# A change to a kernel

A Trainium2 kernel in raw Bass. Each change is traced through the code before it is run; then its result is given, and at the end why.

## The inputs

From the reference program:

~~~python
D_MODEL = 1024
BATCH = 1
SEQ = 512
DEPTH = 2
N_MEM = 256
D_FF = 2816
EPS = 1e-6
ROPE_THETA = 10000.0
GLA_HEADS = 4
GLA_DK = 64
GLA_DV = 128
GLA_RANK = 16
GLA_TAU = 16.0
GLA_CHUNK = 64
GLA_WIDTH = GLA_HEADS * GLA_DV
S5_GROUP = 16
S5_WIDTH = D_MODEL - GLA_WIDTH
S5_GROUPS = S5_WIDTH // S5_GROUP
S5_STATE = 64
S5_DT_MIN = 0.001
S5_DT_MAX = 0.1
ATT_HEADS = 8
ATT_KV_HEADS = 2
ATT_HEAD_DIM = D_MODEL // ATT_HEADS
IDX_HEADS = 8
IDX_DIM = 64
TOPK_MAX = 256
Q_BLOCK = 128
XA_HEADS = 4
XA_HEAD_DIM = D_MODEL // XA_HEADS
N_EVEN = (DEPTH + 1) // 2
N_ODD = DEPTH // 2
EV_SIZES = (GLA_HEADS * GLA_DK, GLA_HEADS * GLA_DK, GLA_WIDTH, GLA_WIDTH, GLA_RANK, S5_WIDTH)
OD_SIZES = (ATT_HEADS * ATT_HEAD_DIM, ATT_KV_HEADS * ATT_HEAD_DIM, ATT_KV_HEADS * ATT_HEAD_DIM,
            IDX_HEADS * IDX_DIM, IDX_DIM, IDX_HEADS)
EV_IN = sum(EV_SIZES)
OD_IN = sum(OD_SIZES)
kernel_name = "hybrid_gla_s5_dsa_macaron_memxattn"
~~~

The reference program's inputs, by name, type and shape:

~~~text
x: float32 [1, 512, 1024]
mem: float32 [1, 256, 1024]
positions: int32 [1, 512]
ffn1_norm: float32 [2, 1024]
ffn1_w_gate: float32 [2, 1024, 2816]
ffn1_w_up: float32 [2, 1024, 2816]
ffn1_w_down: float32 [2, 2816, 1024]
mix_norm: float32 [2, 1024]
ev_w_in: float32 [1, 1024, 2064]
ev_w_out: float32 [1, 1024, 1024]
gla_w_alpha: float32 [1, 16, 256]
gla_b_alpha: float32 [1, 256]
gla_norm: float32 [1, 128]
s5_lambda_re: float32 [1, 32, 64]
s5_lambda_im: float32 [1, 32, 64]
s5_log_dt: float32 [1, 32]
s5_B_re: float32 [1, 32, 64, 16]
s5_B_im: float32 [1, 32, 64, 16]
s5_C_re: float32 [1, 32, 16, 64]
s5_C_im: float32 [1, 32, 16, 64]
s5_D: float32 [1, 32, 16]
s5_w_glu: float32 [1, 512, 512]
s5_b_glu: float32 [1, 512]
od_w_in: float32 [1, 1024, 2120]
od_w_out: float32 [1, 1024, 1024]
xa_norm: float32 [2, 1024]
mem_norm: float32 [1024]
xa_wq: float32 [2, 1024, 1024]
xa_wk: float32 [2, 1024, 1024]
xa_wv: float32 [2, 1024, 1024]
xa_wo: float32 [2, 1024, 1024]
ffn2_norm: float32 [2, 1024]
ffn2_w_gate: float32 [2, 1024, 2816]
ffn2_w_up: float32 [2, 1024, 2816]
ffn2_w_down: float32 [2, 2816, 1024]
final_norm: float32 [1024]
~~~

## The kernel

This version passes the check below. Parts that the changes do not touch are left out, as marked.

~~~python
from contextlib import ExitStack
import numpy as np
import concourse.bass as bass
from concourse import mybir
F32 = mybir.dt.float32
F32R = mybir.dt.float32r
I32 = mybir.dt.int32
ALU = mybir.AluOpType
ACT = mybir.ActivationFunctionType
AX = mybir.AxisListType
P = 128
T = 512
D = 1024
KC = D // P
MEM = 256
FF = 2816
FC = FF // P
EPS = 1e-6
BLK = 1024
HALF = BLK // 2
# ... lines 21 to 27 left out
STRIDE = 4
NK = T // STRIDE
# ... lines 30 to 33 left out
TOPK = 128
# ... lines 35 to 37 left out
MASKED = -1.0e30
# ... lines 39 to 42 left out
FFN_AT = [0, 125, 191, 315]
EV_AT, EV_TILES = 66, 13
EV_V_AT = 79
GLA_ORDER = (["k0", "g0", "g1"] + [f"k{t}" for t in range(1, 10)]
             + [name for t in range(6) for name in (f"o{t}", f"k{10 + t}")] + ["o6", "o7"])
# ... lines 48 to 62 stand in the diff
DOWN_FIRST = [5, 6, 7, 0, 1, 2, 3, 4]
# ... lines 64 to 73 left out
def kv_free(l, t):
# ... lines 75 to 78 left out
    return ("kv_out", t - 1) if 2 <= t < 8 else KV_FREE_0.get(t)
TAP_BANKS = [1, 0, 1]
NORM_TO = [0, 1, 1, 1, 0, 1, 1, 1]
# ... lines 82 to 87 stand in the diff
BEFORE = {name: sum(n for _, n in _SPLITS[:i]) for i, (name, _) in enumerate(_SPLITS)}
# ... lines 89 to 91 left out
X_LO_XA = [BEFORE["xa0"], BEFORE["xa1"]]
# ... lines 93 to 99 stand in the diff
V_MEMG = 72
V_GLAN = 80
V_BALPHA = 81
V_D = 83
# ... lines 104 to 110 stand in the diff
A_MEM = 27 * T
# ... lines 112 to 123 left out
A_ODV = OD_TILES * T
A_SC = A_ODV + 2 * T
A_TAB = FC * T
# ... lines 127 to 129 left out
A_PT = 10 * T
A_XP = 8 * T
A_XPT = A_XP + 4 * T
def build_trunk(nc, xT, memT, pos, vecs, w_alpha, s5b, s5bt, s5c, blocks, mats, mask, rows, stream, out):
    with ExitStack() as ctx:
        def sb(name, shape, dt=F32):
            return ctx.enter_context(nc.sbuf_tensor(name, shape, dt))
        sems = {}
        def S(name):
            if name not in sems:
                sems[name] = ctx.enter_context(nc.semaphore(name))
            return sems[name]
        ps = ctx.enter_context(nc.psum_tensor("ps", [P, 8, T], F32))
        h = sb("h", [P, KC, T])
        X = [sb(f"x{i}", [P, KC, 2, T], F32R) for i in range(2)]
        W = sb("w_split", [P, 2, 2, BLK], F32R)
        raw = sb("w_raw", [P, 2, BLK])
        kv = sb("kv", [P, 8 * T])
        ar = sb("arena", [P, ARENA])
        tg = sb("tg", [P, 2, T])
        tu = sb("tu", [P, 2, T])
        sg = sb("sg", [P, 2, T])
        sq = sb("sq", [P, 2, T])
# ... lines 153 to 159 stand in the diff
        powers = sb("powers", [P, 14, 16])
        tiny = sb("tiny", [P, 12, 16])
        col = sb("col", [P, 64])
# ... lines 163 to 170 stand in the diff
        VM = kv[:, 4 * T:8 * T].rearrange("p (t d) -> p t d", t=2)
        hid = ar[:, 0:FC * T].rearrange("p (k t) -> p k t", t=T)
        memX = X[0][:, 4:8, :, :].rearrange("p a b t -> p (a b t)").rearrange(
            "p (k s m) -> p k s m", k=KC, s=2)
        def area(at, n=T):
            return ar[:, at:at + n]
# ... lines 177 to 189 left out
        od_val = area(A_ODV, 2 * T).rearrange("p (t d) -> p t d", t=4)
        def gain(n, k):
            return vec[:, V_GAIN + 8 * n + k:V_GAIN + 8 * n + k + 1]
        split_ready = S("split_ready")
        block = ctx.enter_context(nc.Block())
        @block.sync
        def _(sp):
            def load(b, s, half):
                c = slice(half * HALF, (half + 1) * HALF)
                src = stream[b] if isinstance(b, int) else stream[bass.ds(b, 1)].rearrange("a p n -> p (a n)")
                sp.dma_start(raw[:, s, c], src[:, c]).then_inc(S(f"raw{s}{'ab'[half]}"), 16)
            def reload(b, s, half):
                sp.wait_ge(split_ready if half else S("half_split"), b - 1)
# ... lines 203 to 205 left out
            sp.dma_start(vec[:], vecs).then_inc(S("vec_in"), 16)
# ... lines 207 to 210 left out
            sp.dma_start(mat[:], mats).then_inc(S("mat_in"), 16)
            sp.dma_start(msk[:], mask).then_inc(S("msk_in"), 16)
# ... lines 213 to 255 stand in the diff
                pe.matmul(dst, wh, xh, start=start, stop=False)
                pe.matmul(dst, wh, xl, start=False, stop=False)
                return pe.matmul(dst, wl, xh, start=False, stop=stop)
# ... lines 259 to 262 left out
            def mean_square(n):
                pe.wait_ge(S("sq_added"), 8 * n + 8)
                pe.wait_ge(*((S("ones_set"), 1) if n == 0 else (S("std_ready"), n)))
                pe.matmul(ps[:, SSQ_BANK, :], ones[:], tg[:, 0, :], start=True, stop=True
                          ).then_inc(S("ssq_done"), 1)
            def tile(b, t, x, free=None, beside=None):
                slot, bank = t
                pe.wait_ge(S("half_split"), b + 1)
                if free is not None:
                    pe.wait_ge(*free)
                for k in range(KC):
                    if k == KC // 2:
                        m.then_inc(S("half_done"), 1)
                        pe.wait_ge(split_ready, b + 1)
                    if beside is not None:
                        beside(k)
                    m = tile_k(bank, slot, x, k, k == 0, k == KC - 1)
                m.then_inc(S("block_done"), 1)
            def project(n, at, nt, x, free_sem, free_base, per, waits0, waits1, between=None, beside=None):
# ... lines 282 to 303 left out
                full, first = (nt - 4) // 4, 1
# ... lines 305 to 420 left out
            def values(at, q, width, banks):
                per = BLK // width
                b = at + q
                pe.wait_ge(S("half_split"), b + 1)
                for kk in range(per):
                    if kk == per // 2:
                        m.then_inc(S("half_done"), 1)
                        pe.wait_ge(split_ready, b + 1)
                    k = q * per + kk
                    for tt in range(4):
                        tc = slice(tt * P, (tt + 1) * P)
                        wc = slice(kk * width, (kk + 1) * width)
                        m = mm3(ps[:, banks[tt], 0:width], X[1][:, k, 0, tc], X[1][:, k, 1, tc],
                                W[:, b % 2, 0, wc], W[:, b % 2, 1, wc], k == 0, k == 7)
                m.then_inc(S("block_done"), 1)
# ... lines 436 to 574 left out
            def s5_outputs(q):
# ... lines 576 to 580 left out
                for r in (3, 0, 1, 2):
                    for c in range(2):
                        for jj in range(4):
                            x = sq[:, c, jj * NK:(jj + 1) * NK]
                            at = r * NK
                            w = c_out((r + 1) % 4, c)[:, (4 * q + jj) * 32:(4 * q + jj + 1) * 32]
                            out_r = ps[32 * jj:32 * jj + 32, OUT_BANK, :]
                            if r == 3:
                                m = pe.matmul(out_r[:, at:at + NK], w, x, start=False, stop=False,
                                              skip_group_check=True)
# ... lines 591 to 594 left out
            def glu(half):
                b = GLA_AT[f"g{half}"]
                for n in (2 * half, 2 * half + 1):
                    pe.wait_ge(S("half_split") if n % 2 == 0 else split_ready, b + 1)
# ... lines 599 to 602 left out
                    for k in range(4):
                        if n == 0:
                            pe.wait_ge(S("x_lo"), X_LO_Y + k + 1)
                        c = slice(((n % 2) * 4 + k) * P, ((n % 2) * 4 + k + 1) * P)
# ... lines 607 to 667 stand in the diff
                        m = pe.matmul(ps[:, 2 + j, 0:nk], Pt[4 * g + j][:, qb * P:(qb + 1) * P],
# ... lines 669 to 680 stand in the diff
                            m = pe.transpose(ps[:, 6 + nt % 2, j * P:(j + 1) * P],
# ... lines 682 to 691 stand in the diff
                        m = pe.matmul(ps[:, 0, :], od_val[:, kc, g * P:(g + 1) * P],
                                      area(A_PT + kc * T), start=(kc == 0), stop=(kc == qb))
                    m.then_inc(S("att_o"), 1)
                    fill(1)
            def cross(l, n, waits0, waits1):
                base, at = XQ_BASE[l], XQ_AT[l]
                def scores(hd):
                    pe.wait_ge(S("proj_out"), base + 2 * hd + 2)
                    if hd == 0:
                        pe.wait_ge(S("kv_out"), 12 * (l + 1))
                        pe.wait_ge(S("std_ready"), n + 1)
# ... lines 703 to 734 left out
                    tile(at + t, ((at + t) % 2, BANKS[t % 4]), 1, (S("proj_out"), base + t - 3))
# ... lines 736 to 747 left out
                tile(EV_AT + t, ((EV_AT + t) % 2, EV_BANKS[(t - 4) % 3]), 1, (S("proj_out"), free))
            def even_inputs():
# ... lines 750 to 768 left out
                pe.wait_ge(S("proj_out"), 13)
# ... lines 770 to 774 left out
            kv_at = [0]
# ... lines 776 to 780 left out
            out_proj(0, OUT_CHUNKS, [X_LO_GLU + k + 1 for k in range(4)] + [X_LO_GLA + k + 1 for k in range(4)],
                     [(S("gla_o"), 3)], beside=lambda t: kv_tile(0, 10 + t) if t < 6 else None)
            cross(0, 2, [(S("h_ready"), 14)], [(S("h_ready"), 16)])
            out_proj(1, [(0, k) for k in range(KC)], [X_LO_XA[0] + max(k + 1, 6) for k in range(8)], [])
# ... lines 785 to 791 stand in the diff
                        kv_tile(1, kv_at[0])
                        kv_at[0] += 1
# ... lines 794 to 801 left out
        def _(act):
            def hi(dst, src, count, **kw):
                act.activation(dst, src, ACT.Copy, **kw).then_inc(S("x_hi"), 1)
# ... lines 805 to 834 left out
            def ffn(f, beside=None, behind=None):
                at, xo = FFN_AT[f], 1 - NORM_TO[FFN_NORM[f]]
# ... lines 837 to 898 left out
            def memory(l):
                m = area(A_MEM, 4 * T).rearrange("p (k m) -> p k m", m=MEM)
                act.wait_ge(S(f"mem_in{l}"), 16)
                for k in range(KC):
                    if k >= 2:
                        act.wait_ge(S("mssq_done"), 8 * l + k - 1)
                    act.activation(sq[:, k % 2, 0:MEM], m[:, k, :], ACT.Square).then_inc(S("msq_ready"), 1)
                act.wait_ge(S("mssq_done"), 8 * l + 8)
                act.wait_ge(S("rstd_ready"), [1, 5][l])
                act.activation(std[:, 0:MEM], ps[:, 1, 0:MEM], ACT.Sqrt, bias=epsc[:, 0:1]
                               ).then_inc(S("mstd"), 1)
# ... lines 910 to 915 left out
            def kv_out(l, t):
                act.wait_ge(S("block_done"), kv_block(l, t) + 1)
                if t < 8:
                    act.activation(KT[:, t, :], ps[:, kv_bank(l, t), 0:MEM], ACT.Copy
                                   ).then_inc(S("kv_out"), 1)
                elif t % 2 == 1:
                    quarter = (t - 8) // 2
                    act.activation(VM[:, :, quarter * MEM:(quarter + 1) * MEM],
                                   ps[:, kv_bank(l, t), :].rearrange("p (m d) -> p m d", m=2), ACT.Copy
                                   ).then_inc(S("kv_out"), 1)
# ... lines 926 to 1010 left out
            def s5():
# ... lines 1012 to 1026 left out
                for tt in range(4):
                    act.activation(val[:, tt, :], ps[:, EV_V_BANKS[tt], :], ACT.Copy,
                                   scale=col[:, 16 + tt:17 + tt]).then_inc(S("gla_v"), 1)
            def glu():
                for n in range(4):
                    act.wait_ge(S("half_done") if n % 2 == 0 else S("block_done"), GLA_AT[f"g{n // 2}"] + 1)
                    if n >= 2:
                        act.wait_ge(S("glu_o"), n - 1)
                    act.activation(sg[:, n % 2, :], ps[:, GLU_BANKS[n], :], ACT.Sigmoid,
                                   bias=vec[:, V_BGLU + n:V_BGLU + n + 1]).then_inc(S("glu_sig"), 1)
# ... lines 1037 to 1040 left out
            def tables():
                act.dma_start(area(A_POS + T).bitcast(I32), pos.to_broadcast([P, T])).then_inc(S("pos_in"), 16)
                for i in range(2):
                    act.wait_ge(S("ang"), i + 1)
                    s, c = area(A_TAB + (2 * i + 1) * T), area(A_TAB + 2 * i * T)
                    act.activation(c, s, ACT.Abs).then_inc(S("ang_abs"), 1)
# ... lines 1047 to 1057 stand in the diff
                    pb, c = (A_P if i % 2 == 0 else A_P1), 16 * (i % 2)
                    return [area(pb + j * T)[:, 0:(qb + 1) * P] for j in range(4)], c
                def exps(i):
                    pr, c = rows_of_unit(i)
                    act.wait_ge(S("att_nm"), i + 1)
                    for j in range(4):
                        act.activation(pr[j], pr[j], ACT.Exp, bias=col[:, c + 4 + j:c + 5 + j],
                                       accum_out=col[:, c + 8 + j:c + 9 + j]).then_inc(S("att_e"), 1)
                def normalise(i):
                    pr, c = rows_of_unit(i)
                    act.wait_ge(S("att_e"), 4 * i + 4)
                    act.wait_ge(S("att_r"), i + 1)
# ... lines 1070 to 1090 stand in the diff
                    fill(1)
# ... lines 1092 to 1123 left out
            kv_next = [0]
            def fill(l, n):
                for _ in range(n):
                    if kv_next[0] < 16:
                        kv_out(l, kv_next[0])
                        kv_next[0] += 1
# ... lines 1130 to 1139 left out
            act.dma_start(area(A_MEM, 4 * T).rearrange("p (k m) -> p k m", m=MEM), memT).then_inc(S("mem_in1"), 16)
# ... lines 1141 to 1149 stand in the diff
            norm(7)
# ... lines 1151 to 1157 left out
        def _(dve):
            step = [0]
            def chain(ins):
                step[0] += 1
                ins.then_inc(S("dve_step"), 1)
                dve.wait_ge(S("dve_step"), step[0])
            def lo_of(dst, src, hi_ap, count):
                dve.wait_ge(S("x_hi"), count)
                dve.tensor_tensor(dst, src, hi_ap.bitcast(F32), ALU.subtract).then_inc(S("x_lo"), 1)
# ... lines 1167 to 1211 left out
            def ffn(f, beside=None, behind=None):
                at, xo = FFN_AT[f], 1 - NORM_TO[FFN_NORM[f]]
                def gate(i, s):
# ... lines 1215 to 1223 left out
                    dst = hid[:, j:j + 1, :] if isinstance(i, int) else hid[:, bass.ds(j, 1), :]
# ... lines 1225 to 1250 left out
                def part(d, d4, count):
                    ch = [6, 7, 4, 5][d4]
                    dve.wait_ge(S("x_hi"), count)
# ... lines 1254 to 1260 left out
                for s in range(2):
                    gate(last, s)
                dve.wait_ge(S("hid_done"), FC * (f + 1))
# ... lines 1264 to 1275 stand in the diff
                            part(bass.ds(i * 4 + s, 1), s, i * 4 + (base + s + 1))
                for d in (20, 21):
                    part(slice(d, d + 1), d % 4, base + d + 1)
                if behind is not None:
                    behind()
            def ev_out(t):
                dve.wait_ge(S("block_done"), EV_AT + t + 1)
                if t < 4:
                    dve.tensor_tensor(by_offset(Pt[t]), ps[:, BANKS[t], :].rearrange("p (k s) -> p k s", s=STRIDE),
                                      rstd[:].rearrange("p (k s) -> p k s", s=STRIDE), ALU.mult
                                      ).then_inc(S("proj_out"), 1)
                else:
                    dve.tensor_tensor(Pt[t], ps[:, EV_BANKS[(t - 4) % 3], :], rstd[:], ALU.mult
                                      ).then_inc(S("proj_out"), 1)
            def tile_out(at, t):
                dve.wait_ge(S("block_done"), at + t + 1)
                dve.tensor_tensor(Pt[t], ps[:, BANKS[t % 4], :], rstd[:], ALU.mult).then_inc(S("proj_out"), 1)
# ... lines 1293 to 1297 left out
            def memory(l):
                m = area(A_MEM, 4 * T).rearrange("p (k m) -> p k m", m=MEM)
                dve.wait_ge(S("mstd"), l + 1)
                dve.reciprocal(std[:, MEM:T], std[:, 0:MEM]).then_inc(S("mrstd"), 1)
                dve.wait_ge(S("mrstd"), l + 1)
                for k in range(KC):
                    g = vec[:, V_MEMG + k:V_MEMG + k + 1]
                    dve.scalar_tensor_tensor(m[:, k, :], m[:, k, :], g, std[:, MEM:T], ALU.mult, ALU.mult
                                             ).then_inc(S("mem_n"), 1)
                dve.wait_ge(S("mem_n"), 8 * l + 8)
# ... lines 1308 to 1403 left out
            def by_group(x):
# ... lines 1405 to 1410 stand in the diff
                    for s in range(2):
                        dve.wait_ge(S(f"tab_out{s}"), 32)
                else:
                    dve.wait_ge(S("s5_mul"), 2 * m)
                gr, gi = power(G_POW + 2 * m)
                cr, ci = by_group(area(A_CRAW)), by_group(area(A_CRAW + T))
                er, ei = by_group(c_out(m, 0)), by_group(c_out(m, 1))
                tA, tB = by_group(tu[:, 0, :]), by_group(tu[:, 1, :])
# ... lines 1419 to 1427 stand in the diff
                dve.wait_ge(S("s5_mul"), 8 + 2 * i)
                lr, li = power(L_POW + 2 * (2 - i))
                br, bi = by_group(area(A_BRAW)), by_group(area(A_BRAW + T))
                dr, di = by_group(b_in(i, 0)), by_group(b_in(i, 1))
                tA, tB = by_group(tu[:, 0, :]), by_group(tu[:, 1, :])
# ... lines 1433 to 1441 stand in the diff
                dve.wait_ge(S("cmask_in"), 16)
# ... lines 1443 to 1466 left out
            def gla():
                def state_step(c):
# ... lines 1469 to 1471 left out
                    for p in range(2):
                        src = ps[:, BANKS[c % 2], p * P:(p + 1) * P]
# ... lines 1474 to 1578 left out
            def glu(n):
                dve.wait_ge(S("glu_sig"), n + 1)
                dve.tensor_tensor(Pt[n], Pt[n], sg[:, n % 2, :], ALU.mult).then_inc(S("glu_o"), 1)
# ... lines 1582 to 1586 left out
            def tables():
                dve.wait_ge(S("pos_in"), 16)
                chain(dve.tensor_copy(area(A_POS), area(A_POS + T).bitcast(I32)))
                for i in range(2):
                    x = area(A_TAB + (2 * i + 1) * T)
                    chain(dve.tensor_scalar(x, area(A_POS), vec[:, V_INVA + i:V_INVA + i + 1], None, ALU.mult))
                    reduce_angle(x, area(A_TAB + 2 * i * T))
                    dve.tensor_scalar(x, x, PI_BELOW, -PI_BELOW, ALU.min, ALU.max).then_inc(S("ang"), 1)
# ... lines 1595 to 1616 stand in the diff
            def indexer_weights():
                dve.wait_ge(S("wi_mm"), 1)
                dve.tensor_scalar(col[:, 32:64].rearrange("p (t i) -> p t i", i=8),
# ... lines 1620 to 1622 left out
            def add_logit(i):
                qb, hd = LOGITS[i]
                nk = (qb + 1) * P
                sc, x = area(A_SC + qb * T)[:, 0:nk], ps[:, i % 2, 0:nk]
                w = col[:, 32 + 8 * qb + hd:33 + 8 * qb + hd]
                dve.wait_ge(S("relu"), i + 1)
                if hd == 0:
                    ins = dve.tensor_scalar(sc, x, w, None, ALU.mult)
                else:
                    dve.wait_ge(S("idx_acc"), i)
                    ins = dve.scalar_tensor_tensor(sc, x, w, sc, ALU.mult, ALU.add)
                ins.then_inc(S("idx_acc"), 1)
                if hd == IDX_HEADS - 1:
                    dve.wait_ge(S("idx_acc"), i + 1)
                    chain(dve.tensor_tensor(sc[:, qb * P:nk], sc[:, qb * P:nk], cmask, ALU.add))
# ... lines 1638 to 1644 stand in the diff
                    topk_at[qb] += 1
                    if topk_at[qb] == TOPK // 8:
# ... lines 1647 to 1684 stand in the diff
                    nk = (qb + 1) * P
                    pb, c = (A_P if i % 2 == 0 else A_P1), 16 * (i % 2)
                    return g, qb, nk, c, area(pb, 4 * T).rearrange("p (j n) -> p j n", j=4)[:, :, 0:nk]
                def front(i):
                    g, qb, nk, c, pr = unit(i)
                    bias = area(A_SC + qb * T)[:, 0:nk].unsqueeze(1).to_broadcast([P, 4, nk])
                    dve.wait_ge(S("att_mm"), i + 1)
                    if i >= 2:
                        dve.wait_ge(S("att_tr"), UNIT_TR[i - 2])
# ... lines 1694 to 1699 left out
                def inverse(i):
                    g, qb, nk, c, pr = unit(i)
                    dve.wait_ge(S("att_e"), 4 * i + 4)
                    dve.reciprocal(col[:, c + 12:c + 16], col[:, c + 8:c + 12]).then_inc(S("att_r"), 1)
                def lower(i):
                    g, qb, nk, c, pr = unit(i)
                    dve.wait_ge(S("x_hi"), X_LO_ATT + i + 1)
                    qc = slice(qb * P, (qb + 1) * P)
                    dve.tensor_tensor(X[g][:, 4 * g:4 * g + 4, 1, qc], ps[:, 0, :].rearrange("p (j q) -> p j q", j=4),
# ... lines 1709 to 1724 stand in the diff
# ... lines 1725 to 1794 left out
def wide(w):
    k, n = w.shape
    return w.reshape(k // P, P, n // P, P).transpose(2, 1, 0, 3)
# ... lines 1798 to 1800 left out
def lay_out(inp):
# ... lines 1802 to 1805 left out
    def cols(v):
        return v.reshape(-1, P).T
    def pad(w):
        return np.concatenate([w, np.zeros((w.shape[0], P - w.shape[1]), f)], axis=1)
    blocks = []
    def add(b):
        blocks.append(b.reshape(b.shape[0], P, BLK))
    def ffn(name, l):
        gate, up = wide(a[f"{name}_w_gate"][l]), wide(a[f"{name}_w_up"][l])
        add(np.stack([gate, up], axis=1).reshape(2 * FC, P, KC, P))
# ... lines 1816 to 1818 left out
    def memory(l):
        wv = a["xa_wv"][l]
        return list(wide(a["xa_wk"][l])) + [
            b for quarter in range(4) for b in rows_of(wv[:, quarter * MEM:(quarter + 1) * MEM], 4)]
# ... lines 1823 to 1825 left out
    add(wide(np.concatenate([u, pad(al), q, k, r], axis=1)))
# ... lines 1827 to 1832 left out
    add(wide(a["xa_wq"][0]))
    add(wide(a["xa_wo"][0]))
# ... lines 1835 to 1845 stand in the diff
    add(wide(a["xa_wo"][1]))
# ... lines 1847 to 1851 left out
# ... lines 1852 to 1862 stand in the diff
        j, e = g // 2, g % 2
        p0 = 32 * (j % 4) + 16 * e
        for c, (b, cc) in enumerate((("s5_B_re", "s5_C_re"), ("s5_B_im", "s5_C_im"))):
# ... lines 1866 to 1878 stand in the diff
# ... lines 1879 to 1897 left out
~~~

## The check

Each version is built for the chip and then run in the instruction-level simulator with its race detector on. The run must end, and the outputs must be finite and agree with the reference within bounds. A version can fail by a data race, a semaphore race, a deadlock, NaN or inf, wrong values, a read of memory that it has not written, or a refusal by the build. The simulator fills memory that was never written with NaN and refuses most reads of bytes that still belong to an earlier tile. The race detector takes semaphore waits and drains, with what follows from them, as order. Queue order serves between TensorE's matmuls and transposes, except in the row-tile case below; on another engine it does not order a compute instruction's write after an earlier compute instruction's read, whatever the distance. It also counts as data races, when nothing orders them, two engines on one PSUM bank and 32-partition quadrant, reads included; two matmuls from different row tiles of one tiling mode into one bank and quadrant; and two Pool instructions in which different Q7 cores both read or both write the same 16 partitions, the cores being counted from each operand's start partition. A wait on an engine's compute instruction covers its earlier compute instructions. Most reads of SBUF or PSUM bytes last written under another tensor's name are refused, padding included.

## Change 1, to the kernel above

~~~diff
--- before.py
+++ after.py
@@ -48,15 +48,17 @@
 GLA_AT = {name: EV_V_AT + 4 + i for i, name in enumerate(GLA_ORDER)}
 def kv_block(l, t):
     if l:
-        return OD_V_AT + 1 + t if t else OD_V_AT - 1
+        return OD_AT + OD_TILES + 2 + t
     return GLA_AT[f"k{t}"]
+def od_block(u):
+    return OD_AT + u if u < 6 else OD_AT + 2 + u
 def out_block(o, t):
     return OUT_AT[o] + t if o else GLA_AT[f"o{t}"]
 OUT_AT = [None, 117, 291, 307]
 XQ_AT = [109, 299]
 LONE = XQ_AT[0] - 1
 OD_AT, OD_TILES = 257, 16
-OD_V_AT = 274
+OD_V_AT = OD_AT + 6
 N_BLOCKS = 381
 BANKS = [2, 4, 3, 5]
 DOWN_BANKS = [0, 2, 4, 3, 5, 6, 7, 1]
@@ -82,6 +84,7 @@
 FFN_NORM = [0, 3, 4, 7]
 OUT_NORM = [2, 3, 6, 7]
 XQ_BASE, OD_BASE = [13, 37], 21
+PAIRS = FFN_AT + XQ_AT + [EV_AT, OD_AT]
 _SPLITS = [("n0", 8), ("h0", FC), ("n1", 8), ("y", 4), ("glu", 4), ("gla", 4), ("n2", 8), ("xa0", 8),
            ("n3", 8), ("h1", FC), ("n4", 8), ("h2", FC), ("n5", 8), ("att", 8), ("n6", 8), ("xa1", 8),
            ("n7", 8), ("h3", FC)]
@@ -93,7 +96,8 @@
 OD_ORDER = [10, 11, 12, 13, 14, 15] + list(range(10))
 ROPE_AT = [u for u in range(OD_TILES) if OD_ORDER[u] != 15]
 LOGITS = [(qb, hd) for qb in (3, 2, 1) for hd in range(IDX_HEADS)]
-LOGIT_TILES = range(7, 15)
+LOGIT_TILES = range(7, 13)
+LOGIT_CHUNKS = (1, 6)
 UNITS = [(g, qb) for qb in (0, 3, 2, 1) for g in range(2)]
 UNIT_TR = [sum(qb + 1 for _, qb in UNITS[:i + 1]) for i in range(len(UNITS))]
 V_GAIN = 0
@@ -104,7 +108,8 @@
 V_BGLU = 87
 V_LRE, V_LIM, V_LDT = 91, 107, 123
 V_INVA, V_INVI = 139, 140
-NV = 141
+V_SIGNA, V_SIGNI = 141, 142
+NV = 143
 C_MAG, C_PH, C_PL = [16 * i for i in range(3)]
 L_POW, G_POW = 0, 6
 A_TIME = FC * T
@@ -153,7 +158,7 @@
         rstd = sb("rstd", [P, T])
         std = sb("std", [P, T])
         vec = sb("vec", [P, NV])
-        mat = sb("mat", [P, 4, P])
+        mat = sb("mat", [P, 2, P])
         msk = sb("msk", [P, P], I32)
         ones = sb("ones", [P, P])
         sc5 = sb("sc5", [P, 48])
@@ -163,8 +168,7 @@
         epsc = sb("epsc", [P, 2])
         s5_tables = nc.dram_tensor("s5_tables", (4, P, 2 * T), F32, kind="Internal").ap()
         ident = mat[:, 0, :]
-        cmask = mat[:, 3, :]
-        gate = sb("gate", [P, 2])
+        cmask = mat[:, 1, :]
         tiny_i = sb("tiny_i", [P, 16], I32)
         Pt = [ar[:, i * T:(i + 1) * T] for i in range(16)]
         KT = kv[:, 0:4 * T].rearrange("p (n m) -> p n m", m=MEM)
@@ -213,43 +217,34 @@
             sp.dma_start(area(A_MEM, 4 * T).rearrange("p (k m) -> p k m", m=MEM), memT).then_inc(S("mem_in0"), 16)
             sp.dma_start(area(A_TIME), rows[0:1, :].to_broadcast([P, T])).then_inc(S("time_in"), 16)
             with sp.Fori(1, LONE // 2) as i:
-                for half in range(2):
-                    for e in range(2):
+                for e in range(2):
+                    for half in range(2):
                         reload(i * 2 + e, e, half)
             for half in range(2):
                 reload(LONE, 0, half)
             with sp.Fori(LONE // 2, N_BLOCKS // 2) as i:
-                for half in range(2):
-                    for e in range(2):
+                for e in range(2):
+                    for half in range(2):
                         reload(i * 2 + (e + 1), 1 - e, half)
         @block.gpsimd
         def _(pool):
-            def split(b, s, half, count, first=False):
-                c = slice(half * HALF, (half + 1) * HALF)
-                pool.wait_ge(S(f"raw{s}{'ab'[half]}"), count * 16)
-                if not first:
+            def split(b, half):
+                s, c = b % 2, slice(half * HALF, (half + 1) * HALF)
+                pool.wait_ge(S(f"raw{s}{'ab'[half]}"), 16 * (b // 2 + 1))
+                if b >= 2:
                     pool.wait_ge(S("block_done") if half else S("half_done"), b - 1)
-                    pool.tensor_tensor(gate[:, 0:1], gate[:, 1:2], gate[:, 1:2], ALU.add)
                 pool.tensor_scalar(W[:, s, 0, c], raw[:, s, c], 1.0, 0.0, ALU.mult, ALU.add
                                    ).then_inc(S(f"w_hi{'ab'[half]}"), 1)
                 pool.wait_ge(S(f"w_hi{'ab'[half]}"), b + 1)
                 pool.tensor_tensor(W[:, s, 1, c], raw[:, s, c], W[:, s, 0, c].bitcast(F32), ALU.subtract
                                    ).then_inc(split_ready if half else S("half_split"), 1)
-            pool.memset(gate[:], 0.0).then_inc(S("gate_set"), 1)
-            pool.wait_ge(S("gate_set"), 1)
-            for half in range(2):
-                for e in range(2):
-                    split(e, e, half, 1, first=True)
-            with pool.Fori(1, LONE // 2) as i:
+            b = 0
+            while b < N_BLOCKS:
+                n = 2 if b in PAIRS else 1
                 for half in range(2):
-                    for e in range(2):
-                        split(i * 2 + e, e, half, i + 1)
-            for half in range(2):
-                split(LONE, 0, half, LONE // 2 + 1)
-            with pool.Fori(LONE // 2, N_BLOCKS // 2) as i:
-                for half in range(2):
-                    for e in range(2):
-                        split(i * 2 + (e + 1), 1 - e, half, i + (e + 1))
+                    for e in range(n):
+                        split(b + e, half)
+                b += n
         @block.tensor
         def _(pe):
             def mm3(dst, wh, wl, xh, xl, start, stop):
@@ -607,61 +602,68 @@
                         m = mm3(ps[:, GLU_BANKS[n], :], W[:, b % 2, 0, c], W[:, b % 2, 1, c],
                                 X[0][:, k, 0, :], X[0][:, k, 1, :], k == 0, k == 3)
                     m.then_inc(S("half_done") if n % 2 == 0 else S("block_done"), 1)
-            def rope(i):
-                pe.wait_ge(S("rope_s"), i + 1)
-                if i == 0:
-                    pe.wait_ge(S("kv_out"), 12)
-                if i >= 2:
-                    pe.wait_ge(S("rope_done"), i - 1)
-                pe.matmul(ps[:, 6 + i % 2, :], mat[:, 2 if i < 5 else 1, :], tg[:, i % 2, :], start=True, stop=True
-                          ).then_inc(S("rope_mm"), 1)
+            def od_values(q):
+                b = OD_V_AT + q
+                if q == 0:
+                    pe.wait_ge(S("std_ready"), 6)
+                    pe.wait_ge(S("rcol_ready"), 2)
+                pe.wait_ge(S("half_split"), b + 1)
+                for kk in range(4):
+                    if kk == 2:
+                        m.then_inc(S("half_done"), 1)
+                        pe.wait_ge(split_ready, b + 1)
+                    k = 4 * q + kk
+                    wc = slice(kk * 2 * P, (kk + 1) * 2 * P)
+                    for tt in range(4):
+                        tc = slice(tt * P, (tt + 1) * P)
+                        dst = ps[:, tt // 2, (tt % 2) * 2 * P:(tt % 2 + 1) * 2 * P]
+                        xh, xl = X[1][:, k, 0, tc], X[1][:, k, 1, tc]
+                        wh, wl = W[:, b % 2, 0, wc], W[:, b % 2, 1, wc]
+                        pe.matmul(dst, xh, wh, start=(k == 0 and tt % 2 == 0), stop=False, skip_group_check=True)
+                        pe.matmul(dst, xh, wl, start=False, stop=False, skip_group_check=True)
+                        m = pe.matmul(dst, xl, wh, start=False, stop=(k == 7), skip_group_check=True)
+                m.then_inc(S("block_done"), 1)
             def indexer_weights():
-                pe.wait_ge(S("rcol_ready"), 2)
+                pe.wait_ge(S("od_v"), 4)
                 pe.wait_ge(S("proj_out"), OD_BASE + 6)
                 for tt in range(4):
                     m = pe.transpose(ps[:, 1, tt * P:(tt + 1) * P], Pt[15][:, tt * P:(tt + 1) * P], ident)
                 m.then_inc(S("wi_mm"), 1)
-            def logit(i):
-                qb, hd = LOGITS[i]
+            def logit_pair(j):
+                qb, first = LOGITS[2 * j]
                 nk = (qb + 1) * P
-                r = slice(64 * (hd % 2), 64 * (hd % 2) + 64)
-                if i == 0:
+                if j == 0:
                     pe.wait_ge(S("rope_done"), 5)
                     pe.wait_ge(S("wi_ready"), 1)
-                if i >= 2:
-                    pe.wait_ge(S("idx_acc"), i - 1)
-                pe.matmul(ps[:, i % 2, 0:nk], Pt[10 + hd // 2][r, qb * P:(qb + 1) * P],
-                          Pt[14][r, 0:nk], start=True, stop=True).then_inc(S("logit_mm"), 1)
+                else:
+                    pe.wait_ge(S("idx_acc"), 2 * j)
+                for e in range(2):
+                    r = slice(64 * e, 64 * e + 64)
+                    pe.matmul(ps[:, e, 0:nk], Pt[10 + first // 2][r, qb * P:(qb + 1) * P],
+                              Pt[14][r, 0:nk], start=True, stop=True).then_inc(S("logit_mm"), 1)
             def odd_inputs():
                 project(5, OD_AT, 4, 1, S("proj_out"), OD_BASE, 1,
                         [(S("h_ready"), 35)], [(S("h_ready"), 40)])
-                rope(0)
                 for u in range(4, OD_TILES):
-                    first = 3 * (u - LOGIT_TILES[0]) if u in LOGIT_TILES else None
                     def beside(k):
-                        if first is not None and k in (3, 6):
-                            logit(first + k // 3 - 1)
-                    tile(OD_AT + u, ((OD_AT + u) % 2, BANKS[u % 4]), 1, (S("proj_out"), OD_BASE + u - 3), beside)
+                        if u in LOGIT_TILES and k in LOGIT_CHUNKS:
+                            logit_pair(2 * (u - LOGIT_TILES[0]) + LOGIT_CHUNKS.index(k))
+                    b = od_block(u)
+                    tile(b, (b % 2, BANKS[u % 4]), 1, (S("proj_out"), OD_BASE + u - 3), beside)
                     if u == 4:
-                        rope(1)
                         rstd_columns(1)
-                    rope(u - 2)
-                    if first is not None:
-                        logit(first + 2)
+                    if u == 5:
+                        od_values(0)
+                        od_values(1)
                     if u == 6:
                         indexer_weights()
-                kv_tile(1, 0)
-                rope(14)
-                pe.wait_ge(S("proj_out"), OD_BASE + OD_TILES)
-                for q in range(2):
-                    values(OD_V_AT, q, 2 * P, BANKS)
             def attention(fill):
                 def scores(i):
                     g, qb = UNITS[i]
                     nk = (qb + 1) * P
+                    pe.wait_ge(S("rope_done"), ROPE_AT.index(OD_ORDER.index(8 + g)) + 1)
                     if i == 0:
-                        pe.wait_ge(S("od_v"), 4)
-                        pe.wait_ge(S("rope_done"), len(ROPE_AT))
+                        pe.wait_ge(S("proj_out"), OD_BASE + OD_TILES)
                     else:
                         pe.wait_ge(S("att_s"), i)
                     for j in range(4):
@@ -669,12 +671,17 @@
                                       Pt[8 + g][:, 0:nk], start=True, stop=True)
                     m.then_inc(S("att_mm"), 1)
                 nt = 0
+                fill(1)
                 scores(0)
+                fill(1)
                 scores(1)
+                fill(2)
                 for i, (g, qb) in enumerate(UNITS):
                     pe.wait_ge(S("att_p"), i + 1)
                     pb = A_P if i % 2 == 0 else A_P1
                     for kc in range(qb + 1):
+                        if kc == 2:
+                            fill(1)
                         if nt >= 2:
                             pe.wait_ge(S("att_t"), nt - 1)
                         for j in range(4):
@@ -682,10 +689,13 @@
                                              area(pb + j * T)[:, kc * P:(kc + 1) * P], ident)
                         m.then_inc(S("att_tr"), 1)
                         nt += 1
+                    if qb < 2:
+                        fill(1)
                     if i + 2 < len(UNITS):
                         scores(i + 2)
-                    fill(1)
-                    if i >= 1:
+                    if i == 0:
+                        pe.wait_ge(S("od_v"), 4)
+                    else:
                         pe.wait_ge(S("x_lo"), X_LO_ATT + i)
                     pe.wait_ge(S("att_t"), nt)
                     for kc in range(qb + 1):
@@ -785,7 +795,7 @@
             ffn(1)
             ffn(2)
             odd_inputs()
-            kv_at[0] = 1
+            kv_at[0] = 0
             def od_fill(n):
                 for _ in range(n):
                     if kv_at[0] < 16:
@@ -1047,11 +1057,31 @@
                     act.wait_ge(S("ang_abs"), i + 1)
                     act.activation(s, s, ACT.Sin).then_inc(S("tab"), 1)
                     act.activation(c, c, ACT.Sin, scale=-1.0, bias=epsc[:, 1:2]).then_inc(S("tab"), 1)
-            def indexer():
-                for i, (qb, hd) in enumerate(LOGITS):
-                    nk = (qb + 1) * P
-                    act.wait_ge(S("logit_mm"), i + 1)
-                    act.activation(ps[:, i % 2, 0:nk], ps[:, i % 2, 0:nk], ACT.Relu).then_inc(S("relu"), 1)
+            def swap(u):
+                i, b = ROPE_AT.index(u), BANKS[u % 4]
+                n = 64 if OD_ORDER[u] < 10 else 32
+                act.wait_ge(S("block_done"), od_block(u) + 1)
+                if i >= 2:
+                    act.wait_ge(S("rope_done"), i - 1)
+                for at in range(0, P, 2 * n):
+                    for lo, up in ((at, at + n), (at + n, at)):
+                        m = act.activation(ps[lo:lo + n, 6 + i % 2, :], ps[up:up + n, b, :], ACT.Copy)
+                m.then_inc(S("rope_s"), 1)
+            def odd_inputs():
+                for u in range(OD_TILES):
+                    if u in LOGIT_TILES:
+                        for i in range(4 * (u - LOGIT_TILES[0]), 4 * (u - LOGIT_TILES[0]) + 4):
+                            nk = (LOGITS[i][0] + 1) * P
+                            act.wait_ge(S("logit_mm"), i + 1)
+                            act.activation(ps[:, i % 2, 0:nk], ps[:, i % 2, 0:nk], ACT.Relu).then_inc(S("relu"), 1)
+                    if u in ROPE_AT:
+                        swap(u)
+                    if u == 5:
+                        act.wait_ge(S("rcol_ready"), 2)
+                        act.wait_ge(S("block_done"), OD_V_AT + 2)
+                        for tt in range(4):
+                            act.activation(od_val[:, tt, :], ps[:, tt // 2, (tt % 2) * 2 * P:(tt % 2 + 1) * 2 * P],
+                                           ACT.Copy, scale=col[:, 16 + tt:17 + tt]).then_inc(S("od_v"), 1)
             def attention(fill):
                 def rows_of_unit(i):
                     g, qb = UNITS[i]
@@ -1070,21 +1100,30 @@
                     for j in range(4):
                         m = act.activation(pr[j], pr[j], ACT.Copy, scale=col[:, c + 12 + j:c + 13 + j])
                     m.then_inc(S("att_p"), 1)
-                nt = 0
+                def copy(i, kc):
+                    nt = UNIT_TR[i] - UNITS[i][1] - 1 + kc
+                    act.wait_ge(S("att_tr"), nt + 1)
+                    if i >= 1 and kc == 0:
+                        act.wait_ge(S("att_o"), i)
+                    act.activation(area(A_PT + kc * T), ps[:, 6 + nt % 2, :], ACT.Copy).then_inc(S("att_t"), 1)
+                fill(1)
                 exps(0)
+                fill(1)
                 normalise(0)
+                fill(2)
                 for i, (g, qb) in enumerate(UNITS):
+                    for kc in range(min(qb + 1, 2)):
+                        copy(i, kc)
                     if i + 1 < len(UNITS):
                         exps(i + 1)
-                    for kc in range(qb + 1):
-                        act.wait_ge(S("att_tr"), nt + 1)
-                        if i >= 1 and kc == 0:
-                            act.wait_ge(S("att_o"), i)
-                        act.activation(area(A_PT + kc * T), ps[:, 6 + nt % 2, :], ACT.Copy).then_inc(S("att_t"), 1)
-                        nt += 1
+                    if qb >= 2:
+                        fill(1)
+                        for kc in range(2, qb + 1):
+                            copy(i, kc)
                     if i + 1 < len(UNITS):
                         normalise(i + 1)
-                    fill(1)
+                    if qb < 2:
+                        fill(1)
                     act.wait_ge(S("att_o"), i + 1)
                     hi(X[g][:, 4 * g:4 * g + 4, 0, qb * P:(qb + 1) * P],
                        ps[:, 0, :].rearrange("p (j q) -> p j q", j=4), 0)
@@ -1141,9 +1180,8 @@
             norm(4)
             ffn(2, lambda: memory_split(1))
             norm(5)
-            indexer()
-            kv_out(1, 0)
-            kv_next[0] = 1
+            odd_inputs()
+            kv_next[0] = 0
             attention(lambda n: fill(1, n))
             norm(6)
             cross(1)
@@ -1264,12 +1302,11 @@
                 if beside is not None:
                     beside()
                 if f == 0:
+                    steps = s5_all_weights()
                     for d in range(4, 20):
                         part(slice(d, d + 1), d % 4, base + d + 1)
-                        if 5 <= d < 9:
-                            s5_output_weights(d - 5)
-                        elif 9 <= d < 12:
-                            s5_input_weights(d - 9)
+                        if 5 <= d < 19:
+                            next(steps)
                 else:
                     with dve.Fori(1, 5) as i:
                         for s in range(4):
@@ -1405,6 +1442,11 @@
                 return x.rearrange("p (j o) -> p j o", j=16)
             def power(at):
                 return (powers[:, at + c, :].unsqueeze(2).to_broadcast([P, 16, 32]) for c in range(2))
+            def s5_all_weights():
+                for m in range(STRIDE):
+                    yield from s5_output_weights(m)
+                for i in range(STRIDE - 1):
+                    yield from s5_input_weights(i)
             def s5_output_weights(m):
                 if m == 0:
                     dve.wait_ge(S("s5c_in"), 16)
@@ -1419,9 +1461,11 @@
                 dve.tensor_tensor(er, cr, gr, ALU.mult)
                 chain(dve.tensor_tensor(tA, ci, gi, ALU.mult))
                 dve.tensor_tensor(ei, cr, gi, ALU.mult)
+                yield
                 chain(dve.tensor_tensor(tB, ci, gr, ALU.mult))
                 dve.tensor_tensor(er, er, tA, ALU.subtract).then_inc(S("s5_mul"), 1)
                 dve.scalar_tensor_tensor(ei, ei, -1.0, tB, ALU.mult, ALU.subtract).then_inc(S("s5_mul"), 1)
+                yield
             def s5_input_weights(i):
                 if i == 0:
                     dve.wait_ge(S("b_raw"), 16)
@@ -1433,9 +1477,11 @@
                 dve.tensor_tensor(dr, br, lr, ALU.mult)
                 chain(dve.tensor_tensor(tA, bi, li, ALU.mult))
                 dve.tensor_tensor(di, br, li, ALU.mult)
+                yield
                 chain(dve.tensor_tensor(tB, bi, lr, ALU.mult))
                 dve.tensor_tensor(dr, dr, tA, ALU.subtract).then_inc(S("s5_mul"), 1)
                 dve.tensor_tensor(di, di, tB, ALU.add).then_inc(S("s5_mul"), 1)
+                yield
             def gla_sums():
                 dve.wait_ge(S("s5_x"), 8)
                 dve.wait_ge(S("g_ln"), 1)
@@ -1595,22 +1641,28 @@
             def fold(kind):
                 if kind == 2:
                     dve.wait_ge(S("tab"), 4)
-                for x in range(2):
-                    t = area(A_TAB + (kind + x) * T)
-                    chain(dve.tensor_tensor(t, t, rstd[:], ALU.mult))
+                sign = vec[:, V_SIGNA + kind // 2:V_SIGNA + kind // 2 + 1]
+                c, s = area(A_TAB + kind * T), area(A_TAB + (kind + 1) * T)
+                dve.tensor_tensor(c, c, rstd[:], ALU.mult)
+                chain(dve.scalar_tensor_tensor(s, s, sign, rstd[:], ALU.mult, ALU.mult))
             def od_first(u):
                 t, src = OD_ORDER[u], ps[:, BANKS[u % 4], :]
-                dve.wait_ge(S("block_done"), OD_AT + u + 1)
+                dve.wait_ge(S("block_done"), od_block(u) + 1)
                 if t == 15:
                     dve.tensor_tensor(Pt[t], src, rstd[:], ALU.mult).then_inc(S("proj_out"), 1)
                     return
-                kind = 0 if t < 10 else 2
-                dve.tensor_tensor(tg[:, ROPE_AT.index(u) % 2, :], src, area(A_TAB + (kind + 1) * T), ALU.mult
-                                  ).then_inc(S("rope_s"), 1)
-                dve.tensor_tensor(Pt[t], src, area(A_TAB + kind * T), ALU.mult).then_inc(S("proj_out"), 1)
-            def od_second(i):
-                u = ROPE_AT[i]
-                dve.wait_ge(S("rope_mm"), i + 1)
+                dve.tensor_tensor(Pt[t], src, area(A_TAB + (0 if t < 10 else 2) * T), ALU.mult)
+            def od_second(u):
+                if OD_ORDER[u] == 15:
+                    return
+                i, kind = ROPE_AT.index(u), 0 if OD_ORDER[u] < 10 else 2
+                dve.wait_ge(S("rope_s"), i + 1)
+                dve.tensor_tensor(ps[:, 6 + i % 2, :], ps[:, 6 + i % 2, :], area(A_TAB + (kind + 1) * T), ALU.mult
+                                  ).then_inc(S("proj_out"), 1)
+            def od_third(u):
+                if OD_ORDER[u] == 15:
+                    return
+                i = ROPE_AT.index(u)
                 dve.wait_ge(S("proj_out"), OD_BASE + u + 1)
                 dve.tensor_tensor(Pt[OD_ORDER[u]], Pt[OD_ORDER[u]], ps[:, 6 + i % 2, :], ALU.add
                                   ).then_inc(S("rope_done"), 1)
@@ -1638,7 +1690,10 @@
             topk_at = {3: 0, 2: 0, 1: 0}
             def topk(count):
                 for _ in range(count):
-                    qb = max(q for q in topk_at if topk_at[q] < TOPK // 8)
+                    left = [q for q in topk_at if topk_at[q] < TOPK // 8]
+                    if not left:
+                        return
+                    qb = max(left)
                     sc = area(A_SC + qb * T)[:, 0:(qb + 1) * P]
                     chain(dve.max(col[:, 32:40], sc))
                     chain(dve.match_replace(sc, col[:, 32:40], sc, TAKEN))
@@ -1647,38 +1702,24 @@
                         chain(dve.tensor_scalar(sc, sc, TAKEN / 2, MASKED, ALU.is_gt, ALU.mult))
             def odd_inputs():
                 fold(2)
-                od_first(0)
-                od_first(1)
-                fold(0)
-                od_second(0)
-                od_first(2)
-                od_second(1)
-                od_first(3)
-                for u in range(4, OD_TILES):
-                    first = 3 * (u - LOGIT_TILES[0]) if u in LOGIT_TILES else None
-                    if first is not None:
-                        add_logit(first)
-                        add_logit(first + 1)
+                for u in range(OD_TILES):
+                    if u in LOGIT_TILES:
+                        for i in range(4 * (u - LOGIT_TILES[0]), 4 * (u - LOGIT_TILES[0]) + 4):
+                            add_logit(i)
+                    od_first(u)
+                    if u >= 1:
+                        od_third(u - 1)
+                    od_second(u)
+                    if u == 1:
+                        fold(0)
                     if u == 4:
-                        od_second(2)
-                        od_first(4)
                         rstd_columns(1)
-                    else:
-                        od_first(u)
-                        od_second(u - 2)
                     if u == 6:
                         indexer_weights()
-                    if first is not None:
-                        add_logit(first + 2)
-                    if u >= 10:
-                        topk(2)
-                od_second(14)
+                    topk(0 if u < 9 else 1 if u < 13 else 2)
+                od_third(OD_TILES - 1)
                 chain(dve.tensor_copy(area(A_SC)[:, 0:P], cmask))
-                topk(8)
-                dve.wait_ge(S("block_done"), OD_V_AT + 2)
-                for tt in range(4):
-                    dve.tensor_scalar(od_val[:, tt, :], ps[:, BANKS[tt], 0:2 * P], col[:, 16 + tt:17 + tt], None,
-                                      ALU.mult).then_inc(S("od_v"), 1)
+                topk(4)
             def attention():
                 def unit(i):
                     g, qb = UNITS[i]
@@ -1709,16 +1750,21 @@
                                       X[g][:, 4 * g:4 * g + 4, 0, qc].bitcast(F32), ALU.subtract
                                       ).then_inc(S("x_lo"), 1)
                 front(0)
+                dve.wait_ge(S("od_v"), 4)
+                topk(1)
+                inverse(0)
                 front(1)
-                inverse(0)
-                topk(2)
+                topk(6)
                 for i in range(len(UNITS)):
+                    if i < 5:
+                        topk(3)
                     if i + 1 < len(UNITS):
                         inverse(i + 1)
+                    if i < 5:
+                        topk(2)
                     if i + 2 < len(UNITS):
                         front(i + 2)
                     lower(i)
-                    topk([5, 5, 8, 8, 0, 0, 0, 0][i])
             def cross(l):
                 at, base = XQ_AT[l], 0
                 def front(hd):
@@ -1835,11 +1881,10 @@
     ffn("ffn2", 0)
     ffn("ffn1", 1)
     q, k, v, qi, ki, wi = np.split(od, np.cumsum([1024, 256, 256, 512, 64]), axis=1)
-    add(wide(np.concatenate([qi, ki, ki, pad(wi), q, k], axis=1)))
-    first, *others = memory(1)
-    add(first[None])
+    add(wide(np.concatenate([qi, ki, ki, pad(wi)], axis=1)))
     add(rows_of(v, 4))
-    for b in others:
+    add(wide(np.concatenate([q, k], axis=1)))
+    for b in memory(1):
         add(b[None])
     add(wide(a["od_w_out"][0])[:, :, [4, 5, 6, 7, 0, 1, 2, 3]])
     add(wide(a["xa_wq"][1]))
@@ -1852,11 +1897,12 @@
     lane = np.arange(P)
     inv_a = (np.float32(10000.0) ** (-(2 * (lane % 64)).astype(f) / np.float32(128)))[:, None].astype(f)
     inv_i = (np.float32(10000.0) ** (-(2 * (lane % 32)).astype(f) / np.float32(64)))[:, None].astype(f)
+    sign_a, sign_i = (np.where(lane % (2 * n) < n, -1.0, 1.0).astype(f)[:, None] for n in (64, 32))
     vecs = np.concatenate(
         [cols(n) for n in norms] + [cols(a["mem_norm"]), cols(a["gla_norm"][0]), cols(a["gla_b_alpha"][0]),
          cols(a["s5_D"][0].reshape(-1)), cols(a["s5_b_glu"][0]),
          cols(a["s5_lambda_re"][0].reshape(-1)), cols(a["s5_lambda_im"][0].reshape(-1)),
-         cols(np.repeat(a["s5_log_dt"][0], 64)), inv_a, inv_i], axis=1)
+         cols(np.repeat(a["s5_log_dt"][0], 64)), inv_a, inv_i, sign_a, sign_i], axis=1)
     s5b = np.zeros((P, 2, 4, P), f)
     s5c, s5bt = (np.zeros((P, 2, S5_TILES, 32), f) for _ in range(2))
     for g in range(32):
@@ -1866,13 +1912,9 @@
             s5b[p0:p0 + 16, c, j // 4, 64 * e:64 * e + 64] = a[b][0, g].T
             s5bt[64 * e:64 * e + 64, c, j, 16 * e:16 * e + 16] = a[b][0, g]
             s5c[64 * e:64 * e + 64, c, j, 16 * e:16 * e + 16] = a[cc][0, g].T
-    mats = np.zeros((P, 4, P), f)
+    mats = np.zeros((P, 2, P), f)
     mats[:, 0] = np.eye(P)
-    for i, half in ((1, 64), (2, 32)):
-        for m in range(P):
-            low = m % (2 * half) < half
-            mats[m + half if low else m - half, i, m] = -1.0 if low else 1.0
-    mats[:, 3] = np.where(lane[None, :] <= lane[:, None], 0.0, MASKED)
+    mats[:, 1] = np.where(lane[None, :] <= lane[:, None], 0.0, MASKED)
     blocks = (lane[:, None] // 32 == lane[None, :] // 32).astype(f)
     mask = ((lane[:, None] // 64 == lane[None, :] // 64) & (lane[:, None] <= lane[None, :])).astype(np.int32)
     rows = np.stack([STRIDE * (np.arange(T) % NK), np.arange(T) % GLA_CHUNK != 0]).astype(f)
~~~

### Trace

1. The diff, hunk by hunk.
- Block numbering: `kv_block(1,t)`, new `od_block`, `OD_V_AT` = 263.
- `PAIRS`, `LOGIT_TILES` 7..12, `LOGIT_CHUNKS` (1, 6); two sign columns, NV = 143.
- `mat` 4→2 planes, `cmask` is plane 1, `gate` gone.
- Sync reload order; Pool split unrolled (sems raw*, half_split, split_ready, half_done, block_done).
- PE: `rope` gone, `od_values` in banks 0/1, `logit_pair`, new `odd_inputs`, more fills and reordered waits in attention.
- ACT: `swap` into banks 6/7, relu and value copies in `odd_inputs`, attention copies regrouped.
- DVE: s5 weights as a generator; `fold`, `od_first`, `od_second`, `od_third`, topk schedule, attention order.
- Host: block order, sign vectors, mats.

2. Numbering. `od_block`: u=0..5 → 257..262; values 263, 264; u=6..15 → 265..274; kv t=0..15 → 275..290; `OUT_AT[2]` = 291. The host adds 4+1+1 = 6 blocks, 2 value blocks, 8+2 = 10, then 16. The two agree. The ki tile duplicates 64 lanes, as `Pt[14][r, ...]` needs.

3. Pool and sync. Can the new order deadlock? A pair runs (b,0),(b+1,0),(b,1),(b+1,1). `split(b+1,0)` waits half_done ≥ b, the first half of block b-1, whose splits precede in the queue. Its raw data comes from a reload waiting half_split ≥ b; the sync queue ahead of it also waits split_ready ≥ b-1, block b-2's second half, split earlier. The raw target 16*(b//2+1) gives 16, 16, 32, 32 for b=0..3, and 16*191 at b=380. Every member of `PAIRS` is reached by the walk: 0, 66, 109, 125, 191, 257, 299, 315. W is rewritten only after half_done or block_done reaches b-1, so PE reads of block b-2 are over. Dropping `gate` removes no wait that guards W or raw. This closes.

4. s5 generator. There are 4+3 calls with two yields each, 14 yields, and `5 <= d < 19` gives 14 `next` calls, so every instruction is issued. `tA`, in `tu[:, 0, :]`, now stays live across one `part` call. Part of `part`'s body is left out, so no finding rests on this.

5. `od_values`. Banks 0 and 1 each hold two 256-column groups. `start` is set only for k==0 and tt even, on the bank's first matmul. The odd tt then finds its bits clear and overwrites, the first of the Trainium skill's idioms for two groups in one bank ("PSUM — Partial Sum Buffer"). half_done after kk=1 covers columns 0..511, the first half. The waits std_ready 6 and rcol_ready 2 stand in front. ACT copies after block_done 265 = `OD_V_AT + 2`, and `indexer_weights` waits od_v 4 before writing bank 1. Closed.

6. Logits. Pair j waits idx_acc 2j, and its two matmuls use rows 0..63 and 64..127 but banks 0 and 1, so the different row tiles never share a bank. Tiles 7..12 carry j = 0..11, i = 0..23. ACT relus i=0..3 before `swap(7)`, and DVE adds 0..3 before `od_first(7)`; PE issues them at k=1 and k=6 of that tile. No cycle. Whether `kv_tile(1, 0)` waits for add_logit(23) before taking its bank lies in the left-out lines of `kv_free`.

7. `swap`, legality. For n=64 it copies partitions 64..127 to 0..63 and back; for n=32 the starts are 0, 32, 64, 96. ACT reads and writes PSUM in fp32. The sign vector is -1 on the low half and +1 on the high half, matching the removed matrices. `od_second` and `od_third` have one PSUM input each. Nothing illegal appears.

8. `swap`, order. Who else touches its source bank? ACT: `act.wait_ge(S("block_done"), od_block(u) + 1)`, then it reads `ps[up:up + n, b, :]` with b = `BANKS[u % 4]`. DVE: `dve.wait_ge(S("block_done"), od_block(u) + 1)`, then `dve.tensor_tensor(Pt[t], src, ...)` with src = `ps[:, BANKS[u % 4], :]`.
- u=0: both wait block_done 258 and read bank 2, all four quadrants. i=0, so swap has no further wait. `od_second(0)` waits rope_s 1, but it follows `od_first(0)` in the queue, so it orders nothing before that read.
- u=6: i=5, swap waits rope_done 4, given by `od_third(3)` at DVE iteration 4. That is before `od_first(6)`, so it does not put that read before the swap. DVE has no rope_s 6 wait until `od_second(6)`, after the read.
- u=15: i=14, swap waits rope_done 13, again from `od_third(u-2)` at iteration 14, before `od_first(15)`.
So ACT and DVE read one bank and the same quadrants on one release with no order either way. The Trainium skill says a ScalarE read beside a VectorE read of one bank × quadrant raises `PSUM_COLLISION`, and mostly returns wrong data. The check counts it as a data race. The old code had DVE alone read these banks: both `rope_s` and `proj_out` came from `od_first`. This suspicion holds.

9. Destination side of `swap`. Bank 6+i%2 is reused after rope_done i-1, i.e. `od_third` of i-2, so the old reader is finished. `od_second` writes it after rope_s i+1, and `od_third` reads after proj_out. PE's tile reuse of bank b waits proj_out, which follows rope_s and the earlier DVE read. Closed.

10. topk count. `TOPK // 8` = 16 rounds for each of three qb, 48 in all. The new schedule gives u=9..12: 4; u=13..15: 6; then 4, 1 and 6: 21. In attention, i=0..4 gives 5 each, 25. The total is 46. `front(2)` has 26 ≥ 16 and `front(4)` has 36 ≥ 32, but `front(6)`, at i=4, has 46 < 48. For qb=1, `topk_at[qb] == TOPK // 8` is never met, so the line turning the scores into a 0/MASKED bias never runs and raw scores enter the attention. The old schedule gave 12+8+2+26 = 48. This second fault would give wrong values.

11. Attention on PE. Scores wait rope_done for their K tile; i=0 waits proj_out 37, and by `od_third` order q tiles are covered; for the K tiles, `OD_ORDER.index(8)` = 14 gives rope_done 14, `index(9)` = 15 gives 15. All q tiles precede. The first `att_o` matmul waits od_v 4. Closed.

12. Weighing. The bank conflict is met first, at block 257, with no order on any schedule. The short topk count comes later and shows only in the output. The forecast is a data race: `swap(0)` on ACT against `od_first(0)` on DVE, both reading PSUM bank 2.

Verdict before the run: it fails with a data race (chance of passing: 3 in 100).

### Result

The version failed with a data race.

~~~text
PsumBankConflict: PSUM bank conflict (core 0): DVE READ(ps) and the earlier Activation READ(ps) both use PSUM bank 2, partitions 0-31, and nothing orders them: the earlier instruction is Activation instruction #404 and engine DVE is only synchronized with Activation instructions through #402.
Prior Instruction I-11366 : ACT Activation out=[dt.float32@ps_set+134144:[[4096, 32], [1, 512]]] in=[dt.float32@ps_set+1024:[[4096, 32], [1, 512]], 0, 1, 0] func=ActivationFunctionType.Copy 
Current Instruction I-13545 : DVE TensorTensor wait:S[block_done]>=258 out=[dt.float32@arena_set+5120:[[15872, 128], [1, 512]]] in=[dt.float32@ps_set+1024:[[4096, 128], [1, 512]], dt.float32@arena_set+12288:[[15872, 128], [1, 512]]] op=AluOpType.mult 
~~~

## Trying a fix

Step 8 found this: Activation #404 is a copy of `swap(0)`, and the DVE read waiting block_done 258 is `od_first(0)`, both on bank 2. The repair can put `od_first` after `rope_s`, whose swap it never blocks. Step 10's short count, 46 of 48, is mended too.

~~~diff
--- before.py
+++ after.py
@@ -1652,4 +1652,5 @@
                     dve.tensor_tensor(Pt[t], src, rstd[:], ALU.mult).then_inc(S("proj_out"), 1)
                     return
+                dve.wait_ge(S("rope_s"), ROPE_AT.index(u) + 1)
                 dve.tensor_tensor(Pt[t], src, area(A_TAB + (0 if t < 10 else 2) * T), ALU.mult)
             def od_second(u):
@@ -1755,5 +1756,5 @@
                 inverse(0)
                 front(1)
-                topk(6)
+                topk(8)
                 for i in range(len(UNITS)):
                     if i < 5:
~~~

Each rotated bank is now read by ACT, then by DVE. `swap` waits at most for `od_third` of two rotated tiles earlier, issued before this `od_first`, so no cycle forms. The top-k count reaches 48 before `front(6)`, and `front(2)` and `front(4)` keep enough rounds. The risk is a hidden fault: `tu` live across `part`, the bank of `kv_tile(1, 0)`, or the regrouped attention, all resting partly on left-out lines. Chance of passing: 72 in 100.

The patched version passed the check.

The pass confirms that `od_first` behind `rope_s` orders the two reads; the patched version was not run on a chip. The wait cures the fault with real order: the DVE read of a bank now starts only after the `swap` of that bank is done. The tile with `OD_ORDER[u] == 15`, which is u = 5, needs no such wait, since `swap` skips it. No run tested the `topk(8)` hunk alone. The risks that the forecast rested on left-out lines did not show.

## Why change 1 failed

The rule comes from the check: two engines on one PSUM bank and quadrant need an order, reads included. Before the change both readers were `od_first` on DVE, so one engine alone read the bank. The Trainium skill, "PSUM — Partial Sum Buffer", says that a ScalarE read beside a VectorE read there raises `PSUM_COLLISION` and mostly returns wrong data, so on a chip the fault could arise whenever the two reads overlap (not run).

The trace in hindsight. The forecast was right. Step 8 decided it: `swap` and `od_first` read `BANKS[u % 4]` on one block_done value. Step 10's second fault, which the failing run did not reach, recounts the same: 4+6+4+1+6+25 = 46 rounds against 48, so qb = 1 stops at 14 of 16. The patched version has 4+6+4+1+8+25 = 48. Step 4 left `part` open and step 6 left `kv_free` open because of left-out lines; the pass of the patched version, which keeps those parts, shows no fault there in the simulator.

To carry over. When a change makes a second engine read or write a PSUM bank and quadrant that another engine also accesses, check that a wait, direct or through a chain of other waits, orders one access after the other. A shared wait on the matmul does not do it, nor does a wait that stands only before a later use of the result.
